# A change to a kernel

A Trainium2 kernel in raw Bass. Each change is traced through the code before it is run; then its result is given, and at the end why.

## The inputs

From the reference program:

~~~python
D_MODEL = 1024
BATCH = 1
SEQ = 512
DEPTH = 1
MEM_LEN = 256
HG_HEADS = 4
HG_DK = 128
HG_DV = 128
HG_WIDTH = HG_HEADS * HG_DV
HG_CHUNK = 64
SG_GROUPS = 4
SG_DIM = 128
SG_WIDTH = SG_GROUPS * SG_DIM
SG_CHUNK = 128
MIX_WIDTH = HG_WIDTH + SG_WIDTH
IN_WIDTH = 4 * HG_WIDTH + 2 * SG_WIDTH
X_HEADS = 4
X_HEAD_DIM = D_MODEL // X_HEADS
D_FF = 2816
ALPHA = (2.0 * DEPTH) ** 0.25
BETA = (8.0 * DEPTH) ** -0.25
LN_EPS = 1e-5
HEAD_DIM = 64
N_Q_HEADS = 8
N_KV_HEADS = 2
Q_PER_KV = N_Q_HEADS // N_KV_HEADS
ATTN_WIDTH = N_Q_HEADS * HEAD_DIM
KV_WIDTH = N_KV_HEADS * HEAD_DIM
ROPE_PAIRS = HEAD_DIM // 4
ROPE_THETA = 10000.0
Q_BLOCK = 128
POOL_WINDOWS = (2, 4, 8, 16)
N_POOL_GROUPS = len(POOL_WINDOWS)
POOL_WIDTH = D_MODEL - ATTN_WIDTH
POOL_GROUP_DIM = POOL_WIDTH // N_POOL_GROUPS
MIX_WIDTH_2 = ATTN_WIDTH + POOL_WIDTH
IN_WIDTH_2 = ATTN_WIDTH + 2 * KV_WIDTH + POOL_WIDTH
D_FF_2 = ((8 * D_MODEL // 3 + 255) // 256) * 256
GRID_W = 64
EPS = 1e-6
def setup_inputs(seed=0):
    out = dict(first_inputs(seed))
    for name, value in second_inputs(seed + 1).items():
        if name != "x":
            out[name + "_2"] = value
    return out
def setup_inputs(seed=0):
    import zlib
    import numpy as np
    out = dict(_drawn_inputs(seed))
    spreads = {}
    factors = {'ln1_b': 4.378,
     'hg_norm_g': 4.742,
     'sg_ln_g': 6.535,
     'sg_ln_b': 8.0,
     'sg_b_s': 4.916,
     'ln2_b': 5.184,
     'mem_ln_g': 8.0,
     'mem_ln_b': 8.0,
     'ln3_b': 5.337,
     'ln4_b': 5.355,
     'q_norm_g_2': 8.0,
     'k_norm_g_2': 8.0,
     'pool_b_2': 5.959,
     'pool_scale_2': 2.829,
     'norm2_g_2': 3.077}
    for name, (base, spread) in spreads.items():
        noise = np.random.default_rng([zlib.crc32(name.encode()), seed]).standard_normal(out[name].shape)
        drawn = base * np.exp(spread * noise) if base else spread * noise
        out[name] = __import__('jax').numpy.asarray(drawn.astype(out[name].dtype))
    for name, factor in factors.items():
        out[name] = (out[name] * factor).astype(out[name].dtype)
    return out
~~~

## The kernel

This version passes the check below. Parts that the changes do not touch are left out, as marked.

~~~python
from contextlib import ExitStack
import numpy as np
import concourse.bass as bass
from concourse import mybir
F32 = mybir.dt.float32
F32R = mybir.dt.float32r
I32 = mybir.dt.int32
ACT = mybir.ActivationFunctionType
ALU = mybir.AluOpType
AX = mybir.AxisListType
P = 128
T = 512
D = 1024
KD = D // P
# ... lines 15 to 19 left out
SG = 4
# ... lines 21 to 30 left out
BANKS = 4
AHEAD = 3
HALF = T // 2
COLS = (slice(0, HALF), slice(HALF, T))
# ... lines 35 to 38 left out
V_POOLB, V_POOLS, V_HGN, V_LB, V_QN, V_KN, V_SGG, V_SGB, V_ROWS = 96, 100, 104, 105, 113, 114, 115, 119, 123
# ... lines 40 to 76 left out
def build(nc, A, out):
    ctx = ExitStack()
    with ctx:
        def sem(name):
            return ctx.enter_context(nc.semaphore(name))
# ... lines 82 to 89 left out
        bank = [ctx.enter_context(nc.psum_tensor(f"bank{i}", [P, T], F32)) for i in range(8)]
# ... lines 91 to 100 left out
        wT = sb("wT", [P, SG, P])
# ... lines 102 to 135 left out
        wsin = take("wsin", [P, SG, P])
# ... lines 137 to 139 left out
        mu = take("mu", [P, SG, T])
        mv = take("mv", [P, SG, T])
# ... lines 142 to 150 left out
        sgb = take("sgb", [P, 2, T])
# ... lines 152 to 156 left out
        shi = take("shi", [P, SG, T], F32R)
        take = region(WORK + 48 * KB)
        slo = take("slo", [P, SG, T], F32R)
# ... lines 160 to 209 left out
        def vcol(row):
            return vecs[:, row:row + 1]
# ... lines 212 to 216 left out
        def add(name, kind, K, n, src, width=P):
# ... lines 218 to 222 left out
        def add_ffn(name, wg, wu, wd):
            t0 = 0
            for part, n in enumerate(PARTS):
                def up(tile, odd, t0=t0):
                    return cols(wu if odd else wg, 0, KD, tile + t0)
                add(f"{name}_up{part}", "up", KD, 2 * n, up)
                add(f"{name}_down{part}", "down", n, KD, lambda j, t0=t0, n=n: cols(wd, t0, n, j))
# ... lines 230 to 233 left out
        add("in", "lin", KD, 24, lambda j: cols(A["w_in"][0], 0, KD, IN_ORDER[j]))
        add("out", "lin", KD, KD, lambda j: cols(A["w_out"][0], 0, KD, j))
        add("mk", "lin", KD, KD, lambda j: cols(A["xa_w_k"][0], 0, KD, j))
        add("mv", "lin", KD, KD, lambda j: A["xa_w_v"][0].rearrange("(k p) f -> p k f", p=P)[
            :, 2 * (j % 4):2 * (j % 4) + 2, j // 4 * T:(j // 4 + 1) * T], T)
        add("xq", "lin", KD, KD, lambda j: cols(A["xa_w_q"][0], 0, KD, j))
        add("xo", "lin", KD, KD, lambda j: cols(A["xa_w_o"][0], 0, KD, j))
        add_ffn("f2", A["ffn2_w_gate"][0], A["ffn2_w_up"][0], A["ffn2_w_down"][0])
        add("in2", "lin", KD, 10, lambda j: cols(A["w_in_2"][0], 0, KD, IN2_ORDER[j]))
        add("out2", "lin", KD, KD, lambda j: cols(A["w_out_2"][0], 0, KD, j))
# ... lines 244 to 254 left out
        block_done = sem("block_done")
        hidden_hi = sem("hidden_hi")
        bank_free = sem("bank_free")
# ... lines 258 to 271 left out
        class NormSignals:
            def __init__(self, s, norms=0, operands=0):
# ... lines 274 to 280 left out
                self.var = Signal(s["variance"], 2 * norms)
# ... lines 282 to 287 left out
        half_sems = {n: sem(f"half_{n}") for n in (
            "first_half_product", "first_half_added", "squares", "sums", "mean", "mean_of_squares", "mean_squared", "variance",
# ... lines 290 to 293 left out
        HALVED = {"ln1": NormSignals(half_sems), "ln3": NormSignals(half_sems, 1, 1), "ln4": NormSignals(half_sems, 2),
# ... lines 295 to 306 left out
            def link(ins):
                n[0] += 1
                ins.then_inc(s, 1)
                eng.wait_ge(s, n[0])
            return link
        POOL, DVE = 0, 1
        DVE_SPLITS = ("out", "mk", "mv", "xq", "xo", "in2", "out2")
# ... lines 314 to 321 left out
        def plain(ph, j):
            return ph.base + j
        def freed(ph, j):
            return plain(ph, j) + 1
# ... lines 326 to 347 left out
        def quarter(p):
            return slice(p * D // 4, (p + 1) * D // 4)
# ... lines 350 to 360 left out
                eng.wait_ge(hi_quarter, 2 * p + b + 1)
            else:
                eng.wait_ge(hi_ready, b + 1)
        def split_quarter_lo(eng, b, p):
            wait_quarter_hi(eng, b, p)
            eng.tensor_tensor(wlo[:, b, quarter(p)], wraw[:, b, quarter(p)], whi[:, b, quarter(p)],
                              ALU.subtract).then_inc(lo_quarter[b] if p < 3 else LO[b][0], 1)
        def wait_quarter_lo(eng, b, p):
            if p < 3:
                eng.wait_ge(lo_quarter[b], p + 1)
            else:
                eng.wait_ge(*LO[b])
        def act_weights(eng, b):
            if b >= len(blocks):
                return
            split_hi(eng, b)
        def pool_weights(eng, b):
            if b >= len(blocks):
                return
            if lo_owner(b) == POOL:
                split_lo(eng, b)
        def dve_weights(eng, b):
            if b >= len(blocks):
                return
# ... lines 385 to 394 stand in the diff
        def multiply(eng, ph, j, xhi, xlo, width=T):
            b = ph.base + j
            o = bank_of(ph, j)[:, 0:width]
            eng.wait_ge(hi_ready, b + 1)
            wait_bank(eng, ph, j)
            for k in range(ph.K):
                w = whi[:, b % 4, k * P:(k + 1) * P]
                eng.matmul(o, w, xhi[:, k, :], start=(k == 0), stop=False)
                eng.matmul(o, w, xlo[:, k, :], start=False, stop=False)
            eng.wait_ge(*LO[b])
            for k in range(ph.K):
                mm = eng.matmul(o, wlo[:, b % RAW, k * P:(k + 1) * P], xhi[:, k, :],
                                start=False, stop=(k == ph.K - 1))
            mm.then_inc(block_done, 1)
        def multiply_two(eng, ph, xhi, xlo, width, ready, order=None):
            eng.wait_ge(hi_ready, ph.base + 2)
            for j in range(2):
                wait_bank(eng, ph, j)
                eng.wait_ge(*LO[ph.base + j])
            for n, k in enumerate(order or range(ph.K)):
                hi = HI_OF.get(ph.name.split("_")[0])
                if hi is None:
                    eng.wait_ge(*ready(n))
                else:
# ... lines 419 to 450 left out
        def wait_block(eng, ph, j):
            eng.wait_ge(block_done, plain(ph, j) + 1)
        NORMS = {"ln1": (True, V_LN1G, V_LN1B), "ln2": (True, V_LN2G, V_LN2B),
                 "ln3": (True, V_LN3G, V_LN3B), "ln4": (True, V_LN4G, V_LN4B),
# ... lines 455 to 458 left out
        HALF_MEAN = {norm: (4, 6) for norm in ("ln1", "ln3", "ln4")}
        HALF_SQ = {"ln1": (5, 7), "ln3": (5, 7), "ln4": (5, 7), "rms1": (bank_number(phases["in2"], 2), 4), "rms2": (5, 7)}
# ... lines 461 to 489 left out
            for name, makers in MAKERS.items():
                for i, m in enumerate(makers):
                    n[m] += 1
                    if name == layer and i == k:
                        return (act_pool, act_dve)[m], n[m]
        def by(layer, k):
            return MAKERS[layer][k]
        HI_OF = {"out": 0, "xq": 8}
        SUM_STEPS = KD - 1
        s_ident = sem("identity_loaded")
        s_x = [sem(f"x_loaded{i}") for i in range(4)]
        s_mem, s_const, s_vec, s_ws, s_rows = (sem(n) for n in
                                                    ("mem_loaded", "consts_loaded", "vectors_loaded",
                                                     "spatial_loaded", "rows_loaded"))
        s_masks = sem("masks_loaded")
        s_fT = sem("scores_turned")
        s_fold = sem("scores_turned_taken")
        s_xT = sem("x_transposed")
        s_xhi = sem("x_hi")
        s_xres = sem("x_residual")
        s_vT0 = sem("vectors_transposed")
        s_vecs = sem("vectors_ready")
        s_lbe = sem("bound_exps")
        s_wsT = sem("spatial_transposed")
# ... lines 514 to 519 stand in the diff
        s_fg = sem("forget_ready")
        s_lf = sem("log_forget")
        s_cum = sem("cum_ready")
        s_ivT = sem("values_transposed")
        s_ivc = sem("values_copied")
        s_arg = sem("decay_args")
        s_dexp = sem("decays")
        s_qk = sem("scaled_qk")
        s_smm = sem("score_products")
        s_put = sem("scores_put")
        s_az = sem("scores_zeroed")
        s_ebd = sem("exp_cum")
        s_kd = sem("key_decay_args")
        s_kde = sem("key_decays")
        s_ke = sem("end_keys")
        s_keT = sem("end_keys_transposed")
        s_kec = sem("end_keys_copied")
        s_um = sem("state_products")
        s_st = sem("states_ready")
        s_om = sem("outputs_product")
        s_osq = sem("outputs_squared")
        s_oss = sem("outputs_square_sum")
        s_ors = sem("outputs_rstd")
        s_on = sem("outputs_normed")
# ... lines 544 to 570 left out
        s_kxh = sem("memory_keys_hi")
# ... lines 572 to 595 left out
        IN_ORDER = ([FZ0 + h for h in range(HG)] + [Q0, IV0, Q0 + 1, IV0 + 1, V0, V0 + 1, V0 + 2, Q0 + 2, IV0 + 2,
                                                    Q0 + 3, IV0 + 3, V0 + 3]
                    + [U0 + g for g in range(SG)] + [G0 + h for h in range(HG)])
# ... lines 599 to 627 left out
        for g, (at, b) in enumerate(((11, 6), (15, 6), (19, 6), (21, 4))):
            if g == SG - 1:
# ... lines 630 to 651 left out
        def in_dst(c):
# ... lines 653 to 655 left out
            return split({IV0: ivt[:, n % 2, :], G0: mg[:, n, :], U0: mu[:, n % SG, :], V0: mv[:, n % SG, :]}[group])
# ... lines 657 to 699 left out
        def rows_of(h):
            return slice(HD * (h % 2), HD * (h % 2) + HD), slice(HD * (1 - h % 2), HD * (1 - h % 2) + HD)
# ... lines 702 to 706 left out
        def _(sp):
# ... lines 708 to 711 left out
            for part in range(4):
                at = slice(part * D // 4, (part + 1) * D // 4)
# ... lines 714 to 726 left out
            vec_rows(V_SGG, A["sg_ln_g"][0], SG)
            vec_rows(V_SGB, A["sg_ln_b"][0], SG)
# ... lines 729 to 749 left out
            sp.dma_start(sgb[:, 0, :], A["sg_b_s"].rearrange("o g c -> o (g c)").broadcast_to([P, T])).then_inc(s_rows, 16)
# ... lines 751 to 758 left out
            for name in ("mk", "mv", "xq", "xo"):
# ... lines 760 to 787 left out
        def _(act):
# ... lines 789 to 802 left out
            def square_tile(ph, norm, j, h=None):
                s, at = HALVED[norm], slice(0, T) if h is None else COLS[h]
                if h == 0:
                    act.wait_ge(*s.added.at(j - 3))
                else:
                    act.wait_ge(bank_free, freed(ph, j))
                if j >= 2:
                    act.wait_ge(*s.sums.at(sum_number(j - 2, h or 0)))
                act.activation(square[:, j % 2, at], res[:, j, at], ACT.Square).then_inc(s.squares.sem, 1)
            def mean_square(norm, h):
                act.wait_ge(*HALVED[norm].mean.at(h + 1))
                act.activation(var[:, 0, COLS[h]], mean_half(norm, h), ACT.Square).then_inc(HALVED[norm].mean_sq.sem, 1)
            def rstd_half(norm, h):
# ... lines 816 to 823 left out
                act.activation(square_half_mean(norm, h), rstd[:, at], ACT.Exp, scale=-0.5).then_inc(s.rstd.sem, 1)
            def affine(norm, h, k):
                s, at = HALVED[norm], COLS[h]
                g, b = vcol(NORMS[norm][1] + k), vcol(NORMS[norm][2] + k)
                act.wait_ge(*s.scaled.at(8 * h + k + 1))
                if norm != "ln4":
                    act.activation(ahi[:, k, at], res[:, k, at], ACT.Identity, bias=b, scale=g).then_inc(s.hi.sem, 1)
                act.activation(res[:, k, at], res[:, k, at], ACT.Identity, bias=b, scale=g).then_inc(s.normed.sem, 1)
            def square_normed(h, k):
# ... lines 833 to 835 left out
                act.wait_ge(*HALVED["ln4"].normed.at(8 * h + k + 1))
# ... lines 837 to 841 left out
            def tail(ph, norm):
                for j in range(4):
                    hi_stream(ph, j)
                    square_tile(ph, norm, j)
                hi_stream(ph, 4)
                for j in range(4, KD):
                    square_tile(ph, norm, j, 0)
                square_tile(ph, norm, 4, 1)
            def layer_norm_halves(ph, nx, norm):
                tail(ph, norm)
                mean_square(norm, 0)
# ... lines 853 to 856 left out
                square_tile(ph, norm, 5, 1)
# ... lines 858 to 860 left out
                square_tile(ph, norm, 6, 1)
                affine(norm, 0, 4)
                square_tile(ph, norm, 7, 1)
# ... lines 864 to 867 left out
                mean_square(norm, 1)
# ... lines 869 to 872 left out
            def scale_norm_halves(ph, nx, norm):
                tail(ph, norm)
                rstd_half(norm, 0)
                hi_stream(ph, 5)
                cast(norm, 0, 0)
                cast(norm, 0, 1)
                square_tile(ph, norm, 5, 1)
                hi_stream(ph, 6)
                cast(norm, 0, 2)
                cast(norm, 0, 3)
                square_tile(ph, norm, 6, 1)
                hi_stream(ph, 7)
                cast(norm, 0, 4)
                square_tile(ph, norm, 7, 1)
                for k in range(5, KD):
                    cast(norm, 0, k)
                hi_stream(nx, 0)
                rstd_half(norm, 1)
                for k in range(KD):
                    cast(norm, 1, k)
            def two_norms_halves(ph, nx):
                tail(ph, "ln4")
                mean_square("ln4", 0)
                hi_stream(ph, 5)
                rstd_half("ln4", 0)
                for k in range(KD):
# ... lines 899 to 918 stand in the diff
                    square_normed(1, k)
                    if k == 1:
                        hi_stream(nx, 0)
                rstd_half("rms1", 1)
                for k in range(KD):
                    cast("rms1", 1, k)
            def use_logs():
                act.preload_act_table_set("natural_log_exp_and_others")
            def second_norm(m):
                if m == 2:
                    act.wait_ge(stat_mean, 1)
                    act.activation(var[:, 0, :], mean_of("ln2"), ACT.Square).then_inc(mean_sq, 1)
                    act.wait_ge(var_ready, 1)
                    link(act.activation(rstd[:, :], var[:, 1, :], ACT.Ln, bias=small[:, S_EPS5:S_EPS5 + 1]))
                    act.activation(square_mean_of("ln2"), rstd[:, :], ACT.Exp, scale=-0.5).then_inc(rstd_ready, 1)
                if m - 1 in LN2_AT:
                    k = LN2_AT[m - 1]
                    act.wait_ge(scaled, k + 1)
                    g, b = vcol(V_LN2G + k), vcol(V_LN2B + k)
                    act.activation(ahi[:, k, :], res[:, k, :], ACT.Identity, bias=b, scale=g).then_inc(hi_act, 1)
                    act.activation(res[:, k, :], res[:, k, :], ACT.Identity, bias=b, scale=g).then_inc(normed, 1)
            def ffn(name, last, once=None):
                for part in range(len(PARTS)):
                    ph = phases[f"{name}_up{part}"]
# ... lines 943 to 971 left out
            def mixer(kind, n):
                if kind == "forget":
# ... lines 974 to 976 left out
                    act.activation(keys(n), split(at), ACT.Sigmoid, scale=-1.0).then_inc(bank_free, 1)
# ... lines 978 to 999 left out
                elif kind == "normed":
                    act.wait_ge(s_oss, n + 1)
                    link(act.activation(ors[:, :], bank[7][:, :], ACT.Ln, bias=small[:, S_EPS5:S_EPS5 + 1]))
                    act.activation(ors[:, :], ors[:, :], ACT.Exp, scale=-0.5).then_inc(s_ors, 1)
                elif kind == "gelu":
                    wait_in(act, V0 + n if n < SG else U0 + n - SG)
                    x = mv[:, n, :] if n < SG else mu[:, n - SG, :]
# ... lines 1007 to 1009 left out
                elif kind == "centre":
                    act.wait_ge(s_sgv, n + 1)
                    link(act.activation(sgr[:, :], sgmv[:, :, 1], ACT.Ln, bias=small[:, S_EPS5:S_EPS5 + 1]))
                    act.activation(sgr[:, :], sgr[:, :], ACT.Exp, scale=-0.5).then_inc(s_sgr, 1)
                elif kind == "silu":
                    wait_in(act, G0 + n)
                    act.activation(mg[:, n, :], mg[:, n, :], ACT.Silu).then_inc(s_act2, 1)
            def operand_hi(first, last):
                for k in OUT_TILES[first:last]:
                    wait_mixed(act, k)
                    act.copy(split(out_hi(k)), mixed(k)).then_inc(hi_act, 1)
            act.preload_act_table_set("sigmoid_and_others")
            for n, tasks in enumerate(plan):
                if 1 <= n <= 2:
                    hi_stream(phases["in"], n)
                if n >= 22:
                    hi_stream(phases["in"], n - 1)
                if n == 23:
                    operand_hi(0, EARLY)
                for task in tasks:
                    mixer(*task)
                if 2 < n < 21:
                    hi_stream(phases["in"], n)
                if n >= 4:
                    if IN_ORDER[n] in (IV0 + 2, IV0 + 3):
# ... lines 1035 to 1040 stand in the diff
                    act.copy(accT[:, :], bank[7][:, 0:HALF]).then_inc(s_fold, 1)
            hi_stream(phases["in"], 23)
            operand_hi(EARLY, 5)
            mixer("silu", 3)
            operand_hi(5, KD)
            use_logs()
            for j in range(KD):
                hi_stream(phases["out"], j)
                square_res(j, phases["out"])
                if j == MEM_AT:
                    act.wait_ge(s_mv, 1)
                    link(act.activation(mrs[:, :], mmv[:, :, 1], ACT.Ln, bias=small[:, S_EPS5:S_EPS5 + 1]))
                    act.activation(mrs[:, :], mrs[:, :], ACT.Exp, scale=-0.5).then_inc(s_mr, 1)
                if j == MEM_AT + 1:
                    for k in range(KD):
                        act.wait_ge(s_ma, k + 1)
                        act.copy(mhi[:, k, :], mval[:, k % MVAL, :]).then_inc(s_mh, 1)
            def key_hi(j):
                wait_block(act, phases["mk"], j)
                act.activation(kxhi[:, j, :], bank_of(phases["mk"], j)[:, 0:MEM], ACT.Identity, scale=(D // XH) ** -0.5).then_inc(s_kxh, 1)
            def query_hi(j):
                wait_block(act, phases["xq"], j)
                act.copy(qxhi[:, j, :], bank_of(phases["xq"], j)[:, :]).then_inc(s_qxh, 1)
            def value_hi(half):
                wait_block(act, phases["mv"], 4 * half + 3)
                for m in range(MT):
                    act.copy(vxhi[:, m, half * T:(half + 1) * T], bank[2 * half + m][:, :]).then_inc(s_vxh, 1)
            for m in range(2 * KD):
                if 1 <= m <= KD:
                    key_hi(m - 1)
                hi_stream(phases["mk"], m)
# ... lines 1072 to 1124 left out
            def prepare(kind, j):
# ... lines 1126 to 1128 left out
                elif kind == "rstd":
                    act.wait_ge(s_hss, j + 1)
                    link(act.activation(r2[:, j % 2, :], bank[4 + j % 2][:, :], ACT.Ln, bias=small[:, S_EPS6:S_EPS6 + 1]))
                    act.activation(r2[:, j % 2, :], r2[:, j % 2, :], ACT.Exp, scale=-0.5).then_inc(s_hrs, 1)
                elif kind == "stack":
                    act.wait_ge(s_hr, j + 1)
                    for n in range(2):
                        own = slice(HD * n, HD * n + HD)
# ... lines 1137 to 1154 left out
            def invert_sums(h):
# ... lines 1156 to 1160 left out
                act.activation(rinv[own, h % 2, :], rinv[other, h % 2, :], ACT.Exp, scale=-1.0).then_inc(s_si, 1)
# ... lines 1162 to 1187 left out
        def _(pool):
# ... lines 1189 to 1197 left out
            def tail(ph, nx, norm):
                for j in range(6):
                    lo_stream(ph, j)
                if norm == "rms1":
                    lo_stream(ph, 6)
                    for k in range(KD):
                        if SQUARED_BY[0][k] == POOL:
                            pool.wait_ge(*HALVED["ln4"].normed.at(k + 1))
                            pool.tensor_tensor(squares[:, k, COLS[0]], res[:, k, COLS[0]], res[:, k, COLS[0]], ALU.mult).then_inc(squared_pool, 1)
# ... lines 1207 to 1271 left out
            for name in ("mk", "mv", "xq"):
# ... lines 1273 to 1278 left out
            for n, g in enumerate(POOL_ORDER):
# ... lines 1280 to 1284 left out
                for lv in range(g + 1):
# ... lines 1286 to 1290 left out
                    link(pool.tensor_tensor(dst[:, lo:lo + wide], src[:, a0:a0 + wide], src[:, a1:a1 + wide], ALU.add))
                    src = dst
                pool.wait_ge(s_rcn[n % 2], 16 * (n // 2 + 1))
                link(pool.tensor_tensor(src[:, 8:8 + T], src[:, 8:8 + T], rcnt[:, n % 2, :], ALU.mult))
# ... lines 1295 to 1298 left out
        def _(dve):
# ... lines 1300 to 1307 left out
            def hidden(ph, j, t0, scale):
# ... lines 1309 to 1313 left out
                dve.scalar_tensor_tensor(out=hval[:, tile % 2, :], in0=gate[:, tile % 2, :], scalar=scale,
                                         in1=bank_of(ph, j)[:, :], op0=ALU.mult, op1=ALU.mult).then_inc(value_done, 1)
# ... lines 1316 to 1318 left out
            def add_res(ph, j, scale):
                wait_block(dve, ph, j)
                dve.scalar_tensor_tensor(out=res[:, j, :], in0=res[:, j, :], scalar=scale,
                                         in1=bank_of(ph, j)[:, :], op0=ALU.mult, op1=ALU.add).then_inc(bank_free, 1)
            def add_sums(j):
# ... lines 1324 to 1329 left out
                dve.tensor_tensor(sum1[:, :], last[0], res[:, j, :], ALU.add)
                dve.tensor_tensor(sum2[:, :], last[1], square[:, j % 2, :], ALU.add).then_inc(sums_done, 1)
            def second_norm(m):
# ... lines 1333 to 1340 left out
                if m in LN2_AT:
# ... lines 1342 to 1344 left out
                    dve.tensor_tensor(res[:, k, :], res[:, k, :], square_mean_of("ln2"), ALU.mult).then_inc(scaled, 1)
# ... lines 1346 to 1349 left out
            def add_half(ph, norm, j, h, scale):
# ... lines 1351 to 1355 left out
                i = dve.scalar_tensor_tensor(out=res[:, j, at], in0=res[:, j, at], scalar=scale,
                                             in1=bank_of(ph, j)[:, at], op0=ALU.mult, op1=ALU.add)
# ... lines 1358 to 1361 left out
            def sum_tile(norm, j, h=None):
                s, at = HALVED[norm], slice(0, T) if h is None else COLS[h]
# ... lines 1364 to 1367 left out
                if NORMS[norm][0]:
                    dve.tensor_tensor(sum1[:, at], last[0], res[:, j, at], ALU.add)
                dve.tensor_tensor(sum2[:, at], last[1], square[:, j % 2, at], ALU.add).then_inc(s.sums.sem, 1)
            def variance(norm, h):
                s, at = HALVED[norm], COLS[h]
                dve.wait_ge(*s.sq.at(h + 1))
                dve.wait_ge(*s.mean_sq.at(h + 1))
                both = square_half_mean(norm, h)
                link(dve.tensor_tensor(both, both, var[:, 0, at], ALU.subtract))
                dve.tensor_scalar(var[:, 1, at], both, 0.0, None, ALU.max).then_inc(s.var.sem, 1)
# ... lines 1378 to 1380 left out
            def scale_tile(norm, h, k):
                s, at = HALVED[norm], COLS[h]
                dve.wait_ge(*s.rstd.at(h + 1))
                dve.tensor_tensor(res[:, k, at], res[:, k, at], square_half_mean(norm, h), ALU.mult).then_inc(s.scaled.sem, 1)
            def standardise(norm, h, k):
                centre(norm, h, k)
                scale_tile(norm, h, k)
            def rescale(norm, h, k):
                s, at = HALVED[norm], COLS[h]
                dve.wait_ge(*s.rstd.at(h + 1))
                if norm == "rms1":
                    dve.wait_ge(*HALVED["ln4"].normed.at(8 * h + k + 1))
                if k >= 4:
                    dve.wait_ge(*low_half(norm, h, k - 4))
                dve.scalar_tensor_tensor(out=scaled_tile(k)[:, at], in0=res[:, k, at], scalar=vcol(NORMS[norm][1] + k),
                                         in1=square_half_mean(norm, h), op0=ALU.mult, op1=ALU.mult).then_inc(s.scaled.sem, 1)
# ... lines 1397 to 1419 left out
            def layer_norm_halves(ph, nx, norm, alpha):
                tail(ph, norm, alpha)
                variance(norm, 0)
# ... lines 1423 to 1428 left out
                standardise(norm, 0, 2)
                low(norm, 0, 0)
                sum_tile(norm, 5, 1)
                standardise(norm, 0, 3)
                standardise(norm, 0, 4)
# ... lines 1434 to 1436 left out
                standardise(norm, 0, 5)
                sum_tile(norm, 6, 1)
                standardise(norm, 0, 6)
                add_half(ph, norm, 7, 1, alpha)
                standardise(norm, 0, 7)
# ... lines 1442 to 1444 left out
                variance(norm, 1)
# ... lines 1446 to 1449 left out
                for k in range(2, KD):
                    standardise(norm, 1, k)
# ... lines 1452 to 1466 left out
                lo_stream(ph, 7)
                rescale(norm, 0, 4)
                sum_tile(norm, 6, 1)
                rescale(norm, 0, 5)
                low(norm, 0, 4)
                add_half(ph, norm, 7, 1, alpha)
                rescale(norm, 0, 6)
                rescale(norm, 0, 7)
                low(norm, 0, 6)
                lo_stream(nx, 0)
                for k in range(KD):
                    rescale(norm, 1, k)
                    if k:
                        low(norm, 1, k - 1)
                low(norm, 1, KD - 1)
            def two_norms_halves(ph, nx, alpha):
                tail(ph, "ln4", alpha)
                variance("ln4", 0)
                centre("ln4", 0, 0)
                centre("ln4", 0, 1)
                scale_tile("ln4", 0, 0)
                scale_tile("ln4", 0, 1)
                add_half(ph, "ln4", 5, 1, alpha)
# ... lines 1490 to 1507 stand in the diff
                    if SQUARED_BY[1][k] == DVE:
                        dve.wait_ge(*HALVED["ln4"].normed.at(8 + k + 1))
                        dve.tensor_tensor(squares[:, k, COLS[1]], res[:, k, COLS[1]], res[:, k, COLS[1]], ALU.mult).then_inc(squared_dve, 1)
                for k in range(KD):
                    rescale("rms1", 1, k)
                    if k >= 1:
                        low("rms1", 1, k - 1)
            def ffn(name, alpha, scale, last, once=None):
                for part in range(len(PARTS)):
                    ph = phases[f"{name}_up{part}"]
                    t0 = part_tile0(ph.name)
                    for j in range(ph.n):
                        if j % 2:
                            hidden(ph, j, t0, scale)
                        if j or ph.base == 0 or part:
                            lo_stream(ph, j)
                    if once and part == 0:
                        once()
                    ph = phases[f"{name}_down{part}"]
                    if last and part == len(PARTS) - 1:
                        last(ph)
                        return
                    for j in range(KD):
# ... lines 1531 to 1552 left out
            def vectors():
                dve.wait_ge(s_vT0, 1)
                link(dve.tensor_copy(vecs[:, 0:V_ROWS], bank[4][:, 0:V_ROWS]))
                link(dve.tensor_scalar(vcol(V_QN), vcol(V_QN), HD ** -0.5, None, ALU.mult))
# ... lines 1557 to 1562 left out
                dve.copy_predicated(wT[:, :, :], cmask[:, :, :].broadcast_to([P, SG, P]),
                                    bank[5][:, :].rearrange("p (g t) -> p g t", g=SG)).then_inc(s_wTr, 1)
                dve.wait_ge(s_lbe, 1)
                link(dve.tensor_tensor(small[:, S_OML:S_OML + 4], small[:, S_E0:S_E0 + 4], small[:, S_E1:S_E1 + 4], ALU.add))
                link(dve.reciprocal(small[:, S_OML:S_OML + 4], small[:, S_OML:S_OML + 4]))
                link(dve.tensor_tensor(small[:, S_LB:S_LB + 4], small[:, S_E0:S_E0 + 4], small[:, S_OML:S_OML + 4], ALU.mult))
                link(dve.tensor_scalar(small[:, S_OML:S_OML + 4], small[:, S_LB:S_LB + 4], -1.0, 1.0, ALU.mult, ALU.add))
            ffn("f1", ALPHA, 0.5, lambda ph: layer_norm_halves(ph, phases["in"], "ln1", 1.0), vectors)
            def level_scale(s):
# ... lines 1572 to 1578 left out
                dve.tensor_tensor(halves(level_w[:, e % 2, :], lv), runs(k, 0, HALF + c, c), runs(d, 0, HALF + c, c), ALU.mult)
                dve.tensor_tensor(halves(level_x[:, e % 2, :], lv), runs(q, c, 3 * HALF - c, c), runs(d, c, HALF - c, c),
                                  ALU.mult).then_inc(s_qk, 1)
# ... lines 1582 to 1597 left out
            def mixer(kind, n):
                if kind == "forget":
                    lb, oml = small[:, S_LB + n:S_LB + n + 1], small[:, S_OML + n:S_OML + n + 1]
                    dve.wait_ge(bank_free, freed(phases["in"], n))
                    link(dve.tensor_scalar(cum[:, n, :], cum[:, n, :], oml, lb, ALU.mult, ALU.add))
                    link(dve.tensor_scalar(cum[:, n, :], cum[:, n, :], 2.0 ** -60, None, ALU.max))
                    dve.tensor_scalar(keys(n), keys(n), oml, None, ALU.mult).then_inc(s_fg, 1)
                elif kind == "scan":
                    dve.wait_ge(s_masks, 48)
                    dve.wait_ge(s_lf, n + 1)
                    dve.tensor_tensor_scan(cum[:, n, :], restart[:, :], cum[:, n, :], 0.0, ALU.mult, ALU.add).then_inc(s_cum, 1)
# ... lines 1609 to 1617 left out
                elif kind == "ends":
# ... lines 1619 to 1625 left out
                    link(dve.tensor_tensor(split(qe[:, :]), queries(n), split(eb[:, :]), ALU.mult))
                    dve.wait_ge(s_kde, n + 1)
                    dve.tensor_tensor(kend[:, 0:HALF], kend[:, 0:HALF], mqk[:, n, 0, 1, :], ALU.mult)
                    dve.tensor_tensor(kend[:, HALF:], kend[:, HALF:], chunk(n, 1, 2), ALU.mult).then_inc(s_ke, 1)
# ... lines 1630 to 1632 left out
                elif kind == "states":
                    dve.wait_ge(s_um, n + 1)
                    link(dve.tensor_copy(state[:, 0, :], bank[7][:, 0:P]))
                    for j in range(1, 3):
                        i = dve.scalar_tensor_tensor(out=state[:, j, :], in0=state[:, j - 1, :],
                                                     scalar=eb[:, (j + 1) * P - 1:(j + 1) * P],
                                                     in1=bank[7][:, j * P:(j + 1) * P], op0=ALU.mult, op1=ALU.add)
# ... lines 1640 to 1642 left out
                elif kind == "normed":
                    dve.wait_ge(s_ors, n + 1)
                    dve.scalar_tensor_tensor(out=queries(n), in0=split(bank[6][:, :]), scalar=vcol(V_HGN), in1=split(ors[:, :]),
                                             op0=ALU.mult, op1=ALU.mult).then_inc(s_on, 1)
                elif kind == "gate":
                    dve.wait_ge(s_act2, n + 1)
                    dve.wait_ge(s_on, n + 1)
                    dve.tensor_tensor(queries(n), queries(n), split(mg[:, n, :]), ALU.mult).then_inc(s_prod, 1)
                elif kind == "centre":
                    pb_ = bank[SPATIAL_BANK[n]]
                    dve.wait_ge(s_gvT, n + 1)
                    for t in range(TT):
                        link(dve.bn_stats(sgst[:, t, :], pb_[:, t * P:(t + 1) * P]))
                    for t in range(TT):
                        i = dve.bn_aggr(sgmv[:, t, :], sgst[:, t, :])
                        if t < TT - 1:
                            link(i)
                    i.then_inc(s_sgv, 1)
                    if n == SG - 1:
                        for g in range(EARLY):
                            mixer("spatial", g)
                    dve.wait_ge(s_sgr, n + 1)
                    for t in range(TT):
                        i = dve.tensor_scalar(vn[:, n, t * P:(t + 1) * P], pb_[:, t * P:(t + 1) * P],
                                              sgmv[:, t, 0:1], sgr[:, t:t + 1], ALU.subtract, ALU.mult)
                    i.then_inc(s_vn, 1)
                elif kind == "bias":
                    dve.wait_ge(s_sm, n + 1)
                    dve.scalar_tensor_tensor(out=mv[:, n, :].rearrange("p (n f) -> p n f", f=P),
                                             in0=bank[MIX_BANK[n]][:, :].rearrange("p (n f) -> p n f", f=P), scalar=vcol(V_SGG + n),
# ... lines 1673 to 1684 stand in the diff
                    dve.tensor_tensor(mu[:, n, :], mu[:, n, :], mv[:, n, :], ALU.mult).then_inc(s_mul, 1)
            GATES = {2: (("forget", 0),), 3: (("forget", 1),), 4: (("forget", 2), ("scan", 0), ("forget", 3))}
            def operand_lo(n):
                k = OUT_TILES[n]
                dve.wait_ge(hi_act, n + 1)
                dve.tensor_tensor(split(out_lo(k)), mixed(k), split(out_hi(k)), ALU.subtract).then_inc(act_dve, 1)
            for n, tasks in enumerate(plan):
                for task in GATES.get(n, ()):
                    mixer(*task)
                if n >= 9 and n % 4 == 1:
                    mixer("states", (n - 9) // 4)
                if n == 23:
                    lo_stream(phases["in"], 22)
                    operand_lo(1)
                for task in tasks:
                    if task[0] not in ("forget", "log"):
                        mixer(*task)
                if 5 <= n < 8:
                    mixer("scan", n - 4)
                if 0 < n < 22:
                    lo_stream(phases["in"], n)
            mixer("bias", 3)
            operand_lo(3)
            mixer("spatial", 3)
# ... lines 1709 to 1712 left out
            for j in range(KD):
# ... lines 1714 to 1724 left out
                if j == MEM_AT:
                    dve.wait_ge(s_mr, 1)
                    for t in range(MT):
                        dve.tensor_scalar(memin[:, t, :], memin[:, t, :], mmv[:, t, 0:1], mrs[:, t:t + 1],
                                          ALU.subtract, ALU.mult).then_inc(s_mn, 1)
                if j == MEM_AT + 1:
                    for k in range(KD):
# ... lines 1732 to 1734 left out
                        dve.tensor_scalar(mval[:, k % MVAL, :], bank[4 + k // 2][:, (k % 2) * MEM:(k % 2 + 1) * MEM],
                                          vcol(V_MEMG + k), vcol(V_MEMB + k), ALU.mult, ALU.add).then_inc(s_ma, 1)
            add_sums(KD - 1)
            for j in range(KD):
                dve.wait_ge(s_kxh, j + 1)
                dve.scalar_tensor_tensor(out=kxlo[:, j, :], in0=bank_of(phases["mk"], j)[:, 0:MEM], scalar=(D // XH) ** -0.5,
                                         in1=kxhi[:, j, :], op0=ALU.mult, op1=ALU.subtract).then_inc(bank_free, 1)
                lo_stream(phases["mk"], j)
                second_norm(j)
            def value_lo(half):
                at = slice(half * T, (half + 1) * T)
# ... lines 1746 to 1749 left out
            for j in range(KD):
                lo_stream(phases["mv"], j)
# ... lines 1752 to 1766 left out
            def cross_normalise(h):
                for t in range(TT):
# ... lines 1769 to 1771 left out
                    dve.tensor_scalar(px[:, h % 2, t, :], px[:, h % 2, t, :], small[:, S_RI + c:S_RI + c + 1], None,
                                      ALU.mult).then_inc(s_pn, 1)
# ... lines 1774 to 1810 left out
            def prepare(kind, j):
# ... lines 1812 to 1816 left out
                if kind == "rstd":
                    dve.wait_ge(s_hrs, j + 1)
                    dve.scalar_tensor_tensor(out=x, in0=x, scalar=vcol(V_QN if j else V_KN), in1=r2[:, j % 2, :],
                                             op0=ALU.mult, op1=ALU.mult).then_inc(s_hn, 1)
                elif kind == "rope":
# ... lines 1822 to 1825 left out
                    link(dve.tensor_tensor(r3[:, :], bank[6 + j % 2][:, :], rope[:, 1, :], ALU.mult))
                    link(dve.tensor_tensor(x, x, rope[:, 0, :], ALU.mult))
                    dve.tensor_tensor(x, x, r3[:, :], ALU.add).then_inc(s_hr, 1)
# ... lines 1829 to 1835 left out
                elif kind == "stack":
                    for n in range(2):
                        own, other = slice(HD * n, HD * n + HD), slice(HD * (1 - n), HD * (1 - n) + HD)
# ... lines 1839 to 1857 left out
            def divide(h):
                own, other = rows_of(h)
                dve.wait_ge(s_si, h + 1)
                dve.tensor_tensor(ao[own, (h // 2) % 2, :], bank[6 + h % 2][own, :], rinv[own, h % 2, :], ALU.mult).then_inc(s_pn, 1)
# ... lines 1862 to 1866 left out
            for h in range(QH):
# ... lines 1868 to 1874 left out
                if 0 <= h - POOL_AT - 1 < 4:
# ... lines 1876 to 1880 left out
                    dve.tensor_scalar(po[:, n % 2, :], bank[5][:, :], vcol(V_POOLB + g), vcol(V_POOLS + g),
                                      ALU.add, ALU.mult).then_inc(s_py, 1)
# ... lines 1883 to 1895 left out
        def _(pe):
# ... lines 1897 to 1910 left out
            def half_stats(ph, norm, h):
                s, at, last = HALVED[norm], COLS[h], KD - 1
                pe.wait_ge(*s.sums.at(sum_number(last - h, h)))
                if NORMS[norm][0]:
                    i = pe.matmul(mean_half(norm, h), mats[:, C_MEAN, :], sum1[:, at], start=True, stop=(h == 0))
                    if h:
                        pe.wait_ge(bank_free, freed(ph, last))
                        i = pe.matmul(mean_half(norm, h), mats[:, C_MEAN, :], res[:, last, at], start=False, stop=True)
                    i.then_inc(s.mean.sem, 1)
                i = pe.matmul(square_half_mean(norm, h), mats[:, C_MEAN, :], sum2[:, at], start=True, stop=(h == 0))
                if h:
                    pe.wait_ge(*s.squares.at(square_number(last, h)))
                    i = pe.matmul(square_half_mean(norm, h), mats[:, C_MEAN, :], square[:, last % 2, at], start=False, stop=True)
                i.then_inc(s.sq.sem, 1)
# ... lines 1925 to 1937 left out
            def tail(ph, norm, xhi, xlo):
# ... lines 1939 to 1942 left out
                for j in range(4, KD):
                    pe.wait_ge(*s.added.at(j - 3))
                    multiply_half(ph, j, 1, xhi, xlo).then_inc(block_done, 1)
                    if j == 4:
                        half_stats(ph, norm, 0)
# ... lines 1948 to 1966 left out
                        if h and k == KD - 1:
                            mm.then_inc(block_done, 1)
            STATS_AT = 3
            def head(nx, norm, between, middle=None):
                pair_half(nx, norm, 0, between)
                wait_bank(pe, nx, 2)
                multiply_half(nx, 2, 0, ahi, alo)
                if middle:
                    middle()
                wait_bank(pe, nx, 3)
                multiply_half(nx, 3, 0, ahi, alo)
                pair_half(nx, norm, 1)
                for j in range(2, 4):
                    multiply_half(nx, j, 1, ahi, alo).then_inc(block_done, 1)
            def one_norm(ph, nx, norm, xhi, xlo):
                tail(ph, norm, xhi, xlo)
                head(nx, norm, lambda k: half_stats(ph, norm, 1) if k == STATS_AT else None)
            def add_square(h, k):
                s, at = HALVED["rms1"], COLS[h]
                pe.wait_ge(*squared(h, k))
                i = pe.matmul(square_half_mean("rms1", h), mats[:, C_MEAN, :], squares[:, k, at], start=(k == 0), stop=(k == KD - 1))
                if k == KD - 1:
                    i.then_inc(s.sq.sem, 1)
# ... lines 1990 to 2000 stand in the diff
                head(nx, "rms1", None, squares)
            def ffn(name, last, once=None):
                for part in range(len(PARTS)):
                    ph = phases[f"{name}_up{part}"]
                    if ph.base == 0:
                        first_blocks(ph)
                    for j in range(0 if part else 2 if ph.base == 0 else 4, ph.n):
                        multiply(pe, ph, j, ahi, alo)
                    if once and part == 0:
                        once()
                    ph = phases[f"{name}_down{part}"]
                    t0 = part_tile0(ph.name)
                    multiply_hidden(pe, ph, t0)
                    if last and part == len(PARTS) - 1:
                        for j in range(2, 4):
                            multiply(pe, ph, j, hhi, hlo)
                        last(ph)
                        return
                    for j in range(1, KD):
                        if j >= 2:
                            multiply(pe, ph, j, hhi, hlo)
                        if part == len(PARTS) - 1 and j >= 1:
                            store_tile(ph, j - 1)
# ... lines 2024 to 2042 left out
            def turn_vectors():
# ... lines 2044 to 2047 left out
                for g in range(SG):
# ... lines 2049 to 2084 left out
            def level_product(s):
# ... lines 2086 to 2088 left out
                if n < len(LEVELS):
                    e = NTH[s]
                    pe.wait_ge(s_qk, e + 1)
                    for j in range(TT // 2):
                        at = slice(j * P, (j + 1) * P)
# ... lines 2094 to 2099 left out
            def mixer(kind, n):
# ... lines 2101 to 2148 left out
                elif kind == "turn":
# ... lines 2150 to 2154 left out
                    four(bank[SPATIAL_BANK[n]], mv[:, n, :], s_gvT)
                elif kind == "row_sums":
                    pe.wait_ge(s_wTr, 1)
                    pe.matmul(bank[6][:, :], mats[:, C_M128, :], wT[:, :, :].rearrange("p g t -> p (g t)"), start=True, stop=True).then_inc(s_ws1, 1)
# ... lines 2159 to 2186 left out
            linear("mk", lambda k: (s_ml, k + 1), mhi, mlo, MEM, after=stats_ln2)
            def multiply_values():
                ph = phases["mv"]
                for j in range(KD):
                    b, half = ph.base + j, j // 4
                    pe.wait_ge(hi_ready, b + 1)
                    if j % 4 == 0:
                        pe.wait_ge(bank_free, freed(phases["mk"], 4 + 2 * half + 1))
                    for n in range(2):
                        k, w = 2 * (j % 4) + n, whi[:, b % 4, n * T:(n + 1) * T]
                        for m in range(MT):
                            o, at = bank[2 * half + m][:, :], slice(m * P, (m + 1) * P)
# ... lines 2199 to 2207 left out
            def cross_scores(h):
# ... lines 2209 to 2214 left out
                for t in range(TT):
                    o, at = bank[SCORE_BANK[h] + t // 2][:, (t % 2) * MEM:(t % 2 + 1) * MEM], slice(t * P, (t + 1) * P)
# ... lines 2217 to 2230 left out
            def cross_attend(h):
                pe.wait_ge(s_pcd, 2 * h + 2)
                if h == 0:
                    pe.wait_ge(bank_free, freed(phases["mv"], KD - 1))
# ... lines 2235 to 2238 left out
                for d in range(2):
                    o, at = bank[ATTEND_BANK[h] + d][:, :], slice((2 * h + d) * P, (2 * h + d + 1) * P)
# ... lines 2241 to 2367 left out
~~~

## The check

Each version is built for the chip and then run in the instruction-level simulator with its race detector on. The run must end, and the outputs must be finite and agree with the reference within bounds. A version can fail by a data race, a semaphore race, a deadlock, NaN or inf, wrong values, a read of memory that it has not written, or a refusal by the build. The simulator fills memory that was never written with NaN and refuses most reads of bytes that still belong to an earlier tile.

## Change 1, to the kernel above

~~~diff
--- before.py
+++ after.py
@@ -385,10 +385,10 @@
             if lo_owner(b) == DVE:
                 split_lo(eng, b)
         def bank_number(ph, j):
-            return plain(ph, j % 2 if ph.name == "in" and j >= 4 else j) % BANKS
+            return plain(ph, j % 2 if ph.name == "in" and j >= 4 else j + 2 if ph.name == "out" else j) % BANKS
         def wait_bank(eng, ph, j):
             last = plain(ph, j) - BANKS
-            if ph.name == "in" and j >= 6 or ph.name == "out" and j < 2:
+            if ph.name == "in" and j >= 6 or ph.name == "mk" and j < 2:
                 last = plain(ph, j - 2)
             if last >= 0:
                 eng.wait_ge(bank_free, last + 1)
@@ -514,6 +514,7 @@
         s_wTz = sem("spatial_zeroed")
         s_wTr = sem("spatial_ready")
         s_ws1 = sem("spatial_row_sums")
+        s_offset = sem("spatial_offset_scaled")
         s_out = sem("out_stored")
         s_oT = sem("out_transposed")
         s_ob = sem("out_copied")
@@ -899,20 +900,18 @@
                     if k == 2:
                         square_tile(ph, "ln4", 5, 1)
                         hi_stream(ph, 6)
-                    if k == 4:
-                        square_tile(ph, "ln4", 6, 1)
-                    if k == 5:
-                        square_tile(ph, "ln4", 7, 1)
-                    if k == 7:
-                        mean_square("ln4", 1)
                     affine("ln4", 0, k)
                     square_normed(0, k)
+                square_tile(ph, "ln4", 6, 1)
+                square_tile(ph, "ln4", 7, 1)
                 rstd_half("rms1", 0)
                 for k in range(KD):
                     cast("rms1", 0, k)
+                    if k == 1:
+                        mean_square("ln4", 1)
                     if k == 3:
                         hi_stream(ph, 7)
-                    if k == 4:
+                    if k == 5:
                         rstd_half("ln4", 1)
                 for k in range(KD):
                     affine("ln4", 1, k)
@@ -1035,6 +1034,11 @@
                         act.wait_ge(s_ivT, IN_ORDER[n] - IV0 - 1)
                     wait_block(act, phases["in"], n)
                     act.copy(in_dst(IN_ORDER[n]), split(bank_of(phases["in"], n)[:, :])).then_inc(bank_free, 1)
+                if n == 6:
+                    act.wait_ge(s_ws1, 1)
+                    for g in range(SG):
+                        at = slice(g * P, (g + 1) * P)
+                        act.activation(sgb[:, 1, at], bank[6][:, at], ACT.Copy, scale=vcol(V_SGB + g)).then_inc(s_offset, 1)
                 if n >= 9 and n % 4 == 1:
                     h = (n - 9) // 4
                     act.wait_ge(s_fT, h + 1)
@@ -1490,18 +1494,17 @@
                 standardise("ln4", 0, 2)
                 sum_tile("ln4", 5, 1)
                 standardise("ln4", 0, 3)
-                standardise("ln4", 0, 4)
+                for k in range(4, KD):
+                    standardise("ln4", 0, k)
                 add_half(ph, "ln4", 6, 1, alpha)
-                standardise("ln4", 0, 5)
                 sum_tile("ln4", 6, 1)
-                standardise("ln4", 0, 6)
                 add_half(ph, "ln4", 7, 1, alpha)
-                standardise("ln4", 0, 7)
-                variance("ln4", 1)
                 for k in range(KD):
                     rescale("rms1", 0, k)
                     if k >= 1:
                         low("rms1", 0, k - 1)
+                    if k == 3:
+                        variance("ln4", 1)
                 for k in range(KD):
                     standardise("ln4", 1, k)
                 for k in range(KD):
@@ -1673,12 +1676,10 @@
                                              in1=sgb[:, 1:2, n * P:(n + 1) * P].broadcast_to([P, TT, P]),
                                              op0=ALU.mult, op1=ALU.add).then_inc(s_so, 1)
                 elif kind == "offset":
-                    dve.wait_ge(s_ws1, 1)
-                    for g in range(SG):
-                        at = slice(g * P, (g + 1) * P)
-                        link(dve.tensor_scalar(sgb[:, 1, at], bank[6][:, at], vcol(V_SGB + g), float(P), ALU.mult, ALU.mult))
                     dve.wait_ge(s_rows, 16)
-                    link(dve.tensor_tensor(sgb[:, 1, :], sgb[:, 1, :], sgb[:, 0, :], ALU.add))
+                    dve.wait_ge(s_offset, SG)
+                    link(dve.scalar_tensor_tensor(out=sgb[:, 1, :], in0=sgb[:, 1, :], scalar=float(P), in1=sgb[:, 0, :],
+                                                  op0=ALU.mult, op1=ALU.add))
                 elif kind == "spatial":
                     dve.wait_ge(s_gv, 4 + n + 1)
                     dve.wait_ge(s_so, n + 1)
@@ -1990,11 +1991,10 @@
             def two_norms(ph, nx):
                 tail(ph, "ln4", hhi, hlo)
                 for k in range(KD):
-                    if k == STATS_AT:
-                        half_stats(ph, "ln4", 1)
                     if k == 0:
                         pe.wait_ge(bank_free, freed(ph, KD - 2))
                     add_square(0, k)
+                half_stats(ph, "ln4", 1)
                 def squares():
                     for k in range(KD):
                         add_square(1, k)
~~~

### Trace

1. The hunks, in order.
- `bank_number` gives "out" tile j the bank of j + 2. `wait_bank` moves its `j - 2` exception from "out" to "mk".
- A new semaphore `s_offset` is added.
- ACT `two_norms_halves`: the squares of tiles 6 and 7, half 1, follow the affine loop. `mean_square("ln4", 1)` moves to cast 1 and `rstd_half("ln4", 1)` to cast 5.
- ACT plan loop, n == 6: four Copy activations go from bank 6 to `sgb[:, 1]`, each incrementing `s_offset`.
- DVE `two_norms_halves`: `standardise` 4..7 precedes `add_half` 6. `variance("ln4", 1)` moves to rescale 3.
- DVE "offset": one `scalar_tensor_tensor` over `sgb` replaces four products and an add.
- PE `two_norms`: `half_stats(ph, "ln4", 1)` follows all eight `add_square(0, k)`.

2. Bank rotation into "out". The f1 blocks number 44 plus 8 per part, so in.base and out.base (in.base + 24) are 0 mod 4. "in" tiles from 4 on alternate banks 0 and 1, so tile 22 holds bank 0 and tile 23 bank 1. Now out 0..3 take banks 2, 3, 0, 1. Out 2 waits for `plain(out, 2) - 4`, which is in 22, and out 3 waits for in 23. These are the right tenants. Out 0 and 1 wait for in 20 and 21, later than in 2 and 3, the last "in" tiles of banks 2 and 3. Out 4 takes bank 2 and waits for out 0. Out 7 takes bank 1 and waits for out 3.

3. Into "mk". mk 0 takes bank 0, last held by out 6; the exception gives mk - 2 = out 6. mk 1 takes bank 1, held by out 7, and waits for out 7. mk 2 takes bank 2, last held by out 4, and waits for out 6. mk 3 takes bank 3, held by out 5, and waits for out 7. Each wait covers the tenant.

4. Could a mixer result still sit in bank 2 or 3 when out 0 starts early? `MIX_BANK` and `SPATIAL_BANK` are left out. The printed tuple `((11, 6), (15, 6), (19, 6), (21, 4))` names banks 6 and 4 for four groups. The printed state and output code uses 7 and 6. If a turned V tile used 2 or 3, its readers in "centre" end at the `s_vn` increment, before the spatial products can use `vn`. No printed line puts a late reader in banks 2 or 3; the left-out tables limit this.

5. ACT offset. At n == 6 ACT has passed `wait_block(in, 6)`, so f1 and ln1 are over. It then waits for `s_ws1` 1, the completion of the bank 6 row sums. Four slices of 128 columns cover 512, and `s_offset` reaches 4 = SG. `vcol(V_SGB + g)` reads vecs columns 119..122, filled in `vectors()` before ln1's affine, which already reads the same tile. ACT may read PSUM and write SBUF, and a [P, 1] scale is an ordinary ACTIVATE operand per the Trainium skill's ScalarE page. Copy is filler in every table set, so no load matters. Values: (sum·b)·128 + row equals the old formula.

6. Does DVE read too early? It waits for `s_rows` 16 and `s_offset` 4 before the combined operation, whose output overlays in0 element for element. `link` orders the following use.

7. Could bank 6 be rewritten while ACT reads it? The next PE writers are left out. ACT frees in 7 only after issuing these four reads, in FIFO order, and in 9 waits for that freeing. Its first listed mixing use of bank 6 is at 11. A PE wait that formerly rested on a DVE signal after "offset" still carries the ACT reads, since DVE waits for all four. The places of "offset" and "row_sums" in the plan are left out; no printed line forms a cycle.

8. two_norms, the half-1 squares. ACT reaches `square_tile(6, 1)` after affine(0, 7), which needs scaled 8. DVE issues `standardise(0, 7)` before `add_half` 6, so scaled 8 arrives. Then `add_half` 6 frees tile 6, ACT squares it, `sum_tile(6, 1)` follows, `add_half` 7 frees tile 7, and ACT squares tile 7. Tile 6 overwrites slot 0 after sum 4, and tile 7 overwrites slot 1 after sum 5, both still waited for. Increment orders of `squares`, `sums` and `bank_free` are unchanged: 5, 6, 7 for `squares` and `bank_free`, 5, 6 for `sums`.

9. PE. After the tail, `wait_ge(bank_free, freed(ph, 6))` is met by `add_half` 6, whose own wait is for the PE block 6 already issued. `add_square(0, 7)` needs normed tile 7, which comes before any half-1 statistic. Then `half_stats` 1 waits for sum (6, 1), freed 7 and square (7, 1); none of them needs rms1. The rms1 half-0 group is in in2's tile-2 bank and ln4's half-1 groups are in banks 6 and 7, so no `first_mm` clears another open group.

10. Is there a cycle between casts and variance? DVE rescale 0 and 1 follow rstd of rms1; ACT casts 0 and 1, then `mean_square` waits for mean 2 from `half_stats`. PE supplies it. ACT goes on to casts 2 and 3. DVE does rescale 3 and `low(2)`, then variance, which waits for sq 2 and mean_sq 2, both supplied. ACT cast 4 waits for rescale 4, after variance; cast 5 likewise; then `rstd_half("ln4", 1)` finds variance 2 done. `hi_stream(ph, 7)` at cast 3 comes before variance is needed. The chain ends.

11. Does early rescale overwrite something `half_stats` 1 still reads? Rescale writes `scaled_tile(k)` in COLS[0]; `half_stats` reads `sum1`, `sum2`, `res` and `square` in COLS[1]. The definition of `scaled_tile` is left out, but the halves are disjoint if it shares [.., T] tiles. `var` and `rstd` use column halves: `mean_square` 1 writes `var[:, 0, COLS[1]]` and rms1's rstd uses COLS[0]. They do not touch.

12. Standardise half 1 follows variance and waits for `s.rstd.at(2)`, which ACT gives at cast 5. By then DVE must have finished rescale 5, which precedes standardise. Casts 6 and 7 follow, and ACT then starts affine(1, 0), which waits for scaled 9. `low(0, 6)` at rescale 7 waits for cast 6, which comes after rstd 2 and needs nothing later from DVE than rescale 6. It is supplied.

13. Weighing. The bank waits match the rotated tenants, the offset is guarded by `s_offset`, and the reordered ln4/rms1 chain has no cycle. The riskiest new access is out 0 and 1 writing banks 2 and 3 early, closed for the "in" tenants by the waits on in 20 and 21; the mixer's left-out bank tables leave some doubt, as does ACT's bank 6 read. The forecast is a pass.

Verdict before the run: it passes the check (chance of passing: 75 in 100).

### Result

The version passed the check.

## Why change 1 passed

A near version failed with a data race:

~~~text
PsumBankConflict: PSUM bank conflict (core 0): PE WRITE(bank0) and the earlier Activation READ(bank0) both use PSUM bank 0, partitions 0-31, and nothing orders them: the earlier instruction is Activation instruction #345 and engine PE is only synchronized with Activation instructions through #341.
Prior Instruction I-1621 : ACT Activation wait:S[block_done]>=107 out=[dt.float32r@kxhi_106_set+1536:[[2048, 128], [1, 256]]] in=[dt.float32@bank0_set:[[512, 128], [1, 256]], 0, 0.0625, 0] func=ActivationFunctionType.Identity  update:S[memory_keys_hi]++1
[cut]
~~~

From that version to this one:

~~~diff
--- before.py
+++ after.py
@@ -386,8 +386,8 @@
                 split_lo(eng, b)
         def bank_number(ph, j):
-            return plain(ph, j % 2 if ph.name == "in" and j >= 4 else j + 2 if ph.name in ("out", "mk") else j) % BANKS
+            return plain(ph, j % 2 if ph.name == "in" and j >= 4 else j + 2 if ph.name == "out" else j) % BANKS
         def wait_bank(eng, ph, j):
             last = plain(ph, j) - BANKS
-            if ph.name == "in" and j >= 6 or ph.name == "mv" and j < 2:
+            if ph.name == "in" and j >= 6 or ph.name == "mk" and j < 2:
                 last = plain(ph, j - 2)
             if last >= 0:
~~~

The easiest place to break was the hard-coded banks of the value product. `multiply_values` writes `bank[2 * half + m]`: banks 0 and 1 for half 0, banks 2 and 3 for half 1. It waits only for `freed(phases["mk"], 4 + 2 * half + 1)`, that is mk 5 and then mk 7. This fits only the plain rotation, where mk 4 to 7 hold banks 0, 1, 2, 3.

The near version rotated mk too, so mk 4 and 5 held banks 2 and 3, and mk 6 and 7 held banks 0 and 1. Its wait for mk 5 left mk 6 in bank 0 uncovered. The message shows this: the ACT read waits for `block_done` 107 and writes `kxhi` at 1536 = 6 × 256, which is `key_hi(6)` on bank 0. PE was synchronized only through #341, not #345. The PE instruction is not named; likely it is half 0's first value product.

Here `j + 2 if ph.name == "out"` excludes mk. The seam moves to out→mk, where mk 0 and 1 take banks 0 and 1 from out 6 and 7. `ph.name == "mk" and j < 2` makes them wait for exactly those tiles.

The rule comes from the code and message, and the Trainium skill's PSUM page agrees: two engines must not use one bank × quadrant at once.

On a chip. No chip run of this version is shown, and a pass in the simulator leaves that open.

The trace in hindsight. The forecast was right. Step 3 carried it: mk 0 and 1 wait for out 6 and out 7, and mk 2 and 3 for later tiles than their tenants. One real risk was never examined: `multiply_values` names its banks directly and waits only for mk 5 and mk 7, the place where the near version failed. Steps 4 and 7 rested on left-out bank tables and PE mixer lines, and step 11 on the left-out `scaled_tile`. The pass settles, for the simulator, the early out writes into banks 2 and 3, the ACT reads of bank 6 and the absence of a deadlock in the reordered ln4/rms1 chain.

To carry over. When one phase's PSUM bank rotation is shifted, recount the tenant at both of its seams, and also check later code that names banks by number and waits for particular tiles, as `multiply_values` does.
